# A change to a kernel

A Trainium2 kernel in Tile. Each change is traced through the code before it is run; then its result is given, and at the end why.

## The inputs

From the reference program:

~~~python
D_MODEL = 1024
BATCH = 1
SEQ = 512
DEPTH = 2
N_MEM = 256
HEAD_DIM = 64
MIX_WIDTH = D_MODEL
MEM_HEADS = 4
MEM_WIDTH = MEM_HEADS * HEAD_DIM
MAIN_WIDTH = MIX_WIDTH - MEM_WIDTH
SB_HEADS = MAIN_WIDTH // HEAD_DIM
CONV_WIDTH = 3
D_FF = -(-8 * D_MODEL // (3 * 256)) * 256
N_A_LAYERS = DEPTH // 2
N_B_LAYERS = DEPTH - N_A_LAYERS
BLOCK_Q = 128
EPS = 1e-6
kernel_name = "shortconv_stickbreaking_yoco_hybrid"
_drawn_inputs = setup_inputs
def setup_inputs(seed: int = 0) -> dict:
    key = jax.random.key(seed)
    ks = jax.random.split(key, 16)
    f32 = jnp.float32
    def nrm(k, shape, fan_in):
        return jax.random.normal(k, shape, f32) * (fan_in ** -0.5)
    def gain(k, shape):
        return jnp.ones(shape, f32) + 0.02 * jax.random.normal(k, shape, f32)
    x = jax.random.normal(ks[0], (BATCH, SEQ, D_MODEL), f32)
    mem = jax.random.normal(ks[1], (BATCH, N_MEM, D_MODEL), f32)
    return {
        "x": x,
        "mem": mem,
        "mix_norm": gain(ks[2], (DEPTH, D_MODEL)),
        "a_in": nrm(ks[3], (N_A_LAYERS, D_MODEL, 3 * MAIN_WIDTH + MEM_WIDTH), D_MODEL),
        "conv_w": nrm(ks[4], (N_A_LAYERS, CONV_WIDTH, MAIN_WIDTH), CONV_WIDTH),
        "b_in": nrm(ks[5], (N_B_LAYERS, D_MODEL, MAIN_WIDTH + MEM_WIDTH), D_MODEL),
        "kv_norm": gain(ks[6], (D_MODEL,)),
        "w_kv_shared": nrm(ks[7], (D_MODEL, 2 * MAIN_WIDTH), D_MODEL),
        "w_mem_kv": nrm(ks[8], (DEPTH, D_MODEL, 2 * MEM_WIDTH), D_MODEL),
        "w_o": nrm(ks[9], (DEPTH, MIX_WIDTH, D_MODEL), MIX_WIDTH),
        "ffn_norm": gain(ks[10], (DEPTH, D_MODEL)),
        "w_gate": nrm(ks[11], (DEPTH, D_MODEL, D_FF), D_MODEL),
        "w_up": nrm(ks[12], (DEPTH, D_MODEL, D_FF), D_MODEL),
        "w_down": nrm(ks[13], (DEPTH, D_FF, D_MODEL), D_FF),
        "mem_norm": gain(ks[14], (D_MODEL,)),
        "final_norm": gain(ks[15], (D_MODEL,)),
    }
def setup_inputs(seed=0):
    import zlib
    import numpy as np
    out = dict(_drawn_inputs(seed))
    spreads = {}
    factors = {'kv_norm': 19.279, 'ffn_norm': 3.429, 'mem_norm': 8.0, 'final_norm': 8.218}
    for name, (base, spread) in spreads.items():
        noise = np.random.default_rng([zlib.crc32(name.encode()), seed]).standard_normal(out[name].shape)
        drawn = base * np.exp(spread * noise) if base else spread * noise
        out[name] = __import__('jax').numpy.asarray(drawn.astype(out[name].dtype))
    for name, factor in factors.items():
        out[name] = (out[name] * factor).astype(out[name].dtype)
    return out
~~~

## The kernel

This version passes the check below. Parts that the changes do not touch are left out, as marked.

~~~python
import heapq
from contextlib import ExitStack
import concourse.bass as bass
import concourse.tile as tile
from concourse import mybir
from concourse.masks import make_identity
from concourse._compat import with_exitstack
F32 = mybir.dt.float32
F32R = mybir.dt.float32r
BF16 = mybir.dt.bfloat16
AF = mybir.ActivationFunctionType
ALU = mybir.AluOpType
AX = mybir.AxisListType
P = 128
D = 1024
S = 512
NT = S // P
KT = D // P
M = 256
NM = M // P
HD = 64
MAIN = 768
MEMW = 256
PAIRS = MAIN // P
CONV = 3
EPS = 1e-6
SCALE = 0.125
HI, LO = 0, 1
A_BUFS = 25
W_BUFS = 9
RAW_BUFS = 2
T_BUFS = 9
BIG_BUFS = 2
FF_GROUPS = ((0, 4), (4, 8), (8, 11))
SEVEN = FF_GROUPS[:2]
TAIL = 3
WARM = 14, 28
STICK_PACE = 4900
MEM_PACE = 12000, 10000
TURN_PACE = 600
LAG_OUT = 8000
LAG_OUT_LATE = 6000
LAG_DOWN = 8000
LAG_MEM = 6000
LAG_NEXT = 3000
LAG_SECOND = 3000
TURN_AFTER = 2
SUM_AFTER = 5
class Lanes:
    def __init__(self):
        self.now = 0
        self.heap = []
        self.n = 0
        self.live = set()
    def spawn(self, gen, after=0):
        self.n += 1
        self.live.add(gen)
        heapq.heappush(self.heap, (self.now + after, self.n, gen))
        return gen
    def step(self, gen):
        try:
            return next(gen)
        except StopIteration:
            self.live.discard(gen)
            return None
    def pump(self):
        while self.heap and self.heap[0][0] <= self.now:
            due, n, gen = heapq.heappop(self.heap)
            wait = self.step(gen)
            if wait is not None:
                heapq.heappush(self.heap, (max(due + wait, self.now - 2000), n, gen))
    def finish(self, *gens):
        for gen in gens:
            while gen in self.live:
                self.step(gen)
        self.heap = [e for e in self.heap if e[2] in self.live]
        heapq.heapify(self.heap)
    def until(self, gen, ready):
        while not ready():
            assert gen in self.live
            self.step(gen)
@with_exitstack
def trunk(ctx: ExitStack, tc: tile.TileContext, x, mem, mix_norm, a_in, conv_w, b_in,
          kv_norm, w_kv_shared, w_mem_kv, w_o, ffn_norm, w_gate, w_up, w_down,
          mem_norm, final_norm, out):
    nc = tc.nc
    lanes = Lanes()
    const = ctx.enter_context(tc.tile_pool(name="const", bufs=1))
    wpool = ctx.enter_context(tc.tile_pool(name="wpool", bufs=2))
    apool = ctx.enter_context(tc.tile_pool(name="apool", bufs=A_BUFS))
    tpool = ctx.enter_context(tc.tile_pool(name="tpool", bufs=T_BUFS))
    small = ctx.enter_context(tc.tile_pool(name="small", bufs=8))
    ps = ctx.enter_context(tc.tile_pool(name="ps", bufs=4, space=bass.MemoryType.PSUM))
    def slot(shape, dtype, name):
        return apool.tile(shape, dtype, tag="a", name=name)
    def t2(shape, dtype, name):
        return tpool.tile(shape, dtype, tag="t2", name=name)
    def acc(name):
        return ps.tile([P, 512], F32, tag="acc", name=name, bufs=4)
    def att(name):
        return ps.tile([P, 512], F32, tag="att", name=name, bufs=4)
    def mm(dst, a, b, start, stop):
        nc.tensor.matmul(dst, a, b, start=start, stop=stop)
        n = 1
        for d in dst.shape[1:]:
            n *= d
        lanes.now += n
    def transpose(dst, src, idn):
        keep(nc.tensor.transpose(dst, src, idn))
        lanes.now += P
    ordered = [True]
    def keep(ins):
        if ordered[0]:
            tc.keep_in_program_order(ins)
    def hi_of(dst, src):
        keep(nc.scalar.activation(dst, src, AF.Copy))
    def lo_of(dst, src, hi):
        keep(nc.vector.tensor_tensor(dst, src, hi.bitcast(F32), ALU.subtract))
    nw = [0]
    def raw_tile(shape):
        nw[0] += 1
        return wpool.tile(shape, F32, tag="raw", name=f"raw{nw[0]}", bufs=RAW_BUFS)
    def big_tile(shape, dtype, name):
        return wpool.tile(shape, dtype, tag="big", name=name, bufs=BIG_BUFS)
    def split(raw, nk, n):
        nw[0] += 1
        h = wpool.tile([P, nk, n], F32R, tag="w", name=f"wh{nw[0]}", bufs=W_BUFS)
        l = wpool.tile([P, nk, n], F32R, tag="w", name=f"wl{nw[0]}", bufs=W_BUFS)
        hi_of(h, raw)
        lo_of(l, raw, h)
        return h, l
    def load_cols(w, c0, parts=1):
        raw = raw_tile([P, KT, 256])
        n = 256 // parts
        for i in range(parts):
            nc.sync.dma_start(raw[:, :, i * n:(i + 1) * n],
                              w[:, c0 + i * n:c0 + (i + 1) * n].rearrange("(k p) c -> p k c", p=P))
        return raw
    def cols(w, c0, raw=None):
        raw = load_cols(w, c0) if raw is None else raw
        return [lambda h=h: split(raw[:, :, h * P:(h + 1) * P], KT, P) for h in range(2)]
    def rows(w, pieces, c0, n):
        for i in range(0, len(pieces), 2):
            two = pieces[i:i + 2]
# ... lines 145 to 155 left out
    xt = [const.tile([P, D], F32, name=f"x{t}") for t in range(NT)]
    def load_x(t):
        nc.sync.dma_start(xt[t], x[0, t * P:(t + 1) * P, :])
    ident = const.tile([P, P], F32, name="ident")
    make_identity(nc, ident)
    minus_half = const.tile([P, 1], F32, name="minus_half")
    nc.gpsimd.memset(minus_half, -0.5)
    m_rows = const.tile([16, P], F32, name="m_rows")
# ... lines 164 to 170 left out
    NP = 50
    p_rows = const.tile([NP, P], F32, name="p_rows")
# ... lines 173 to 177 left out
    def warm_up(n):
        for i in range(n):
            transpose(warm[:, i % 4 * P:(i % 4 + 1) * P], ident, ident)
    def columns(src, n, name):
        b = att(f"tr_{name}")
        transpose(b[:, :n], src, ident[:n, :n])
        c = const.tile([P, n], F32, name=name)
        keep(nc.vector.tensor_copy(c, b[:, :n]))
        return c
# ... lines 187 to 190 left out
    def load_table(func, after):
        nc.scalar.activation(small.tile([P, 1], F32, tag="table", name=f"table_{func}"), after, func)
    def sum_tile(name):
        return small.tile([P, 2], F32, tag="ss", name=f"ss_{name}")
    def square_sum(ss, xrow, hf, name, dve=False):
        row = xrow[:, hf * 512:(hf + 1) * 512]
        junk = tpool.tile([P, 512], BF16, tag="junk", name=f"junk_{name}{hf}", bufs=2)
        if dve:
            keep(nc.vector.scalar_tensor_tensor(junk, row, 1.0 / D, row, ALU.mult, ALU.mult,
                                                accum_out=ss[:, hf:hf + 1]))
        else:
            keep(nc.scalar.activation(junk, row, AF.Square, scale=1.0 / 32.0, accum_out=ss[:, hf:hf + 1]))
    def rstd_of(ss, name):
        m = small.tile([P, 1], F32, tag="ms", name=f"ms_{name}")
        keep(nc.vector.tensor_scalar(m, ss[:, 0:1], ss[:, 1:2], EPS, ALU.add, ALU.add))
        r = small.tile([P, 1], F32, tag="rstd", name=f"rstd_{name}")
        nc.gpsimd.tensor_tensor(r, m, minus_half, ALU.pow)
        return r
    class Feat:
        def __init__(self, name, width):
            self.per = 1024 // width
            self.name = name
            self.t = [[slot([P, self.per, width], F32R, f"{name}{hl}{g}")
                       for g in range(KT // self.per)] for hl in "hl"]
        def at(self, kt, hl, lo, hi):
            return self.t[hl][kt // self.per][:, kt % self.per, lo:hi]
    class Normed:
        def __init__(self, into, lag, paired=False):
            self.into, self.lag, self.paired = into, lag, paired
            self.name = into[0][0].name
            self.xn = {}
            self.chains = []
        def add(self, t, src, r):
            xn = slot([P, D], F32, f"xn_{self.name}{t}")
            keep(nc.vector.tensor_scalar(xn[:, 0:512], src[:, 0:512], r, None, ALU.mult))
            keep(nc.scalar.activation(xn[:, 512:D], src[:, 512:D], AF.Copy, scale=r))
            self.xn[t] = xn
            if t % 2:
                after = self.lag + (LAG_SECOND if t > 1 else 0)
                self.chains.append([lanes.spawn(g, after + i * LAG_NEXT)
                                    for i, g in enumerate(self.turn(t // 2))])
        def turn(self, tp):
            two = [self.xn.pop(2 * tp + u) for u in range(2)]
            banks = []
            def split(i, g):
                feat, gain = self.into[i]
                parts = []
                for j in range(2):
                    k = 2 * g + j
                    parts.append([feat.at(k, hl, tp * 256, (tp + 1) * 256) for hl in (HI, LO)]
                                 + [banks[g][:, j * 256:(j + 1) * 256], gain[:, k:k + 1]])
                for group in ([parts] if self.paired else [[p] for p in parts]):
                    for h, _, src, gc in group:
                        keep(nc.scalar.activation(h, src, AF.Copy, scale=gc))
                    for h, l, src, gc in group:
                        keep(nc.vector.scalar_tensor_tensor(l, src, gc, h.bitcast(F32), ALU.mult, ALU.subtract))
            def first():
                for g in range(KT // 2):
                    b = att(f"tr_{self.name}{tp}{g}")
                    banks.append(b)
                    for j in range(2):
                        for u in range(2):
                            transpose(b[:, (2 * j + u) * P:(2 * j + u + 1) * P],
                                      two[u][:, (2 * g + j) * P:(2 * g + j + 1) * P], ident)
                    split(0, g)
                    if g < KT // 2 - 1:
                        yield TURN_PACE
            def other(i):
                for g in range(KT // 2):
                    split(i, g)
                    yield TURN_PACE
            return [first()] + [other(i) for i in range(1, len(self.into))]
    def three(dst, a, b, first, last):
        mm(dst, a(HI), b(HI), first, False)
        mm(dst, a(HI), b(LO), False, False)
        mm(dst, a(LO), b(HI), False, last)
    def by_feature(dst, w, feat, lo, hi, steps=None):
        if steps is not None:
            for n, (k, a, b) in enumerate(steps):
                mm(dst, w[a][:, k, :], feat.at(k, b, lo, hi), n == 0, n == 3 * KT - 1)
            return
        for k in range(KT):
            three(dst, lambda hl: w[hl][:, k, :], lambda hl: feat.at(k, hl, lo, hi), k == 0, k == KT - 1)
            lanes.pump()
    def as_they_come(i):
        two = lambda g, a, b: [(k, a, b) for k in (2 * g, 2 * g + 1)]
        G = range(KT // 2)
        if i:
            return ([s for g in G for s in two(g, HI, HI) + two(g, HI, LO)] +
                    [s for g in G for s in two(g, LO, HI)])
        steps = []
        for g in range(KT // 2 + 1):
            steps += (two(g, HI, HI) + two(g, LO, HI) if g < KT // 2 else []) + (two(g - 1, HI, LO) if g else [])
        return steps
    class Opening:
        def __init__(self, make, first, second):
            self.make = make
            self.first, self.second = first, second
        def prepare(self):
            self.gets = self.first() + self.second()
            self.w = [get() for get in self.gets[:2]]
        def run(self, feat, chains, order=lambda i: None):
            banks = []
            for s0, s1, need in ((0, 256, chains[0]), (256, 512, chains[1])):
                lanes.finish(need[0])
                for i in range(4):
                    if i == len(self.w):
                        self.w.append(self.gets[i]())
                    if i == len(banks):
                        banks.append(self.make(i))
                    by_feature(banks[i][:, s0:s1], self.w[i], feat, s0, s1, order(i) if s0 == 0 else None)
            return banks
    def by_token(w, pieces, c0, n, lhs, ntok, name, done, tail=1):
        banks = [acc(f"{name}{t}") for t in range(ntok)]
        got = []
        nk = sum(len(p) for p in pieces)
        at = 0
        for i, (kts, wp) in enumerate(rows(w, pieces, c0, n)):
            got.append((at, kts, wp))
            at += len(kts)
            if i >= len(pieces) - tail and i != len(pieces) - 1:
                continue
            for t in range(ntok):
                for a, ks, (wh, wl) in got:
                    for j, k in enumerate(ks):
                        three(banks[t][:, :n], lambda hl: lhs(k, hl, t), lambda hl: (wh, wl)[hl][:, j, :],
                              a + j == 0, a + j == nk - 1)
                        lanes.pump()
                if i == len(pieces) - 1:
                    done(t, banks[t])
            got = []
    def normed(t, src, into, name, dve):
        ss = sum_tile(name)
        for hf in range(2):
            square_sum(ss, src, hf, name, dve[hf])
        into.add(t, src, rstd_of(ss, name))
# ... lines 327 to 330 left out
    for t in range(2):
        for hf in range(2):
            square_sum(ss01[t], xt[t], hf, f"x{t}", hf == 1)
        r01.append(rstd_of(ss01[t], f"x{t}"))
    for t in range(2):
        nx.add(t, xt[t], r01[t])
    first = Opening(lambda i: acc(f"pa{i}"), lambda: cols(a_in[0], 3 * MAIN, first_raw[0]),
                    lambda: cols(a_in[0], MAIN, first_raw[1]))
    first.gets = first.first() + first.second()
    first.w = [first.gets[0]()]
    lanes.finish(*nx.chains[0])
    first.w.append(first.gets[1]())
    ss23 = {t: sum_tile(f"x{t}") for t in range(2, NT)}
    for t in range(2, NT):
        for hf in range(2):
            square_sum(ss23[t], xt[t], hf, f"x{t}", hf == 1)
    for t in range(2, NT):
        r = rstd_of(ss23[t], f"x{t}")
        first.w.append(first.gets[t]())
        nx.add(t, xt[t], r)
    ordered[0] = False
    memt = [slot([P, D], F32, f"mem{m}") for m in range(NM)]
    for m in range(NM):
        nc.sync.dma_start(memt[m], mem[0, m * P:(m + 1) * P, :])
    p_cols = columns(p_rows, NP, "p_cols")
    g_ffn = [p_cols[:, 0:8], p_cols[:, 8:16]]
    g_kv, cw, g_mem = p_cols[:, 16:24], p_cols[:, 24:42], p_cols[:, 42:50]
    banks = first.run(hmix, nx.chains, as_they_come)
    memT = Feat("memT", M)
    nm = Normed([(memT, g_mem)], LAG_MEM)
    for m in range(NM):
        normed(m, memt[m], nm, f"m{m}", (False, False))
    def queries(b, name):
        q = slot([P, 2, S], F32R, name)
        for hh in range(2):
            r = hh * HD
            own, other = slice(r, r + HD), slice(HD - r, P - r)
            nc.scalar.activation(q[own, hh, :], b[own, :], AF.Copy, scale=SCALE)
            nc.vector.scalar_tensor_tensor(q[other, hh, :], b[own, :], SCALE, q[own, hh, :].bitcast(F32),
                                           ALU.mult, ALU.subtract)
        return q
    def keys(b, kd, kl):
        for hh in range(2):
            r = hh * HD
            own, other = slice(r, r + HD), slice(HD - r, P - r)
            hi_of(kd[own, hh, :], b[own, :])
            hi_of(kd[other, hh, :], b[own, :])
            lo_of(kl[own, hh, :], b[own, :], kd[own, hh, :])
    def scores_of(dst, q, hh, t, kd, kl):
        mm(dst, q[:, hh, t * P:(t + 1) * P], kd, True, False)
        mm(dst, q[:, hh, t * P:(t + 1) * P], kl, False, True)
    def zero_rows(kl):
        for hh in range(2):
            nc.gpsimd.memset(kl[HD - hh * HD:P - hh * HD, hh, :].bitcast(F32), 0.0)
    def mem_kv(layer):
        mk = []
        mv = slot([P, 2, 4, 2, HD], F32R, f"mv{layer}")
        w = w_mem_kv[layer]
        for c, get in enumerate(cols(w, 0)):
            b = acc(f"mk{layer}{c}")
            by_feature(b[:, :M], get(), memT, 0, M)
            k = slot([P, 4, M], F32R, f"mk{layer}{c}")
            zero_rows(k[:, 2:4, :])
            keys(b[:, :M], k[:, 0:2, :], k[:, 2:4, :])
            mk.append(k)
        def done(t, b):
            src = b[:, :MEMW].rearrange("p (h d) -> p h d", h=4)
            hi_of(mv[:, t, :, HI, :], src)
            lo_of(mv[:, t, :, LO, :], src, mv[:, t, :, HI, :])
        by_token(w, [[0, 1, 2, 3], [4, 5, 6, 7]], MEMW, MEMW,
                 lambda k, hl, t: memT.at(k, hl, t * P, (t + 1) * P), NM, f"mv{layer}", done)
        return mk, mv
    def stacked_pv(pv, r, yf, name):
        tmp = t2([P, S], F32, f"pv_{name}")
        nc.scalar.activation(tmp[r:r + HD, :], pv[HD:P, :], AF.Copy)
        nc.vector.tensor_tensor(yf[r:r + HD, :], pv[0:HD, :], tmp[r:r + HD, :], ALU.add)
    def split_y(yf, name):
        y = slot([P, 2, S], F32R, name)
        hi_of(y[:, HI, :], yf)
        lo_of(y[:, LO, :], yf, y[:, HI, :])
        return y
    def mem_attention(qs, layer, ys, pace):
        mk, mv = mkv[layer]
        prob, pT, yfs = {}, {}, {}
        def scores(head, tp):
            pair, nm = head // 2, f"{layer}{head}{tp}"
            sc = att(f"sc{nm}")
            for u in range(2):
                t = 2 * tp + u
# ... lines 420 to 422 left out
            mx = small.tile([P, 2], F32, tag="mx", name=f"mx{nm}")
            nc.vector.tensor_reduce(mx, sc3, axis=AX.X, op=ALU.max, negate=True)
            pr = t2([P, 2, M], F32, f"pr{nm}")
            sm = small.tile([P, 2], F32, tag="sm", name=f"sm{nm}")
            for u in range(2):
                nc.scalar.activation(pr[:, u, :], sc3[:, u, :], AF.Exp, bias=mx[:, u:u + 1],
                                     accum_out=sm[:, u:u + 1])
            rs = small.tile([P, 2], F32, tag="rs", name=f"rs{nm}")
            nc.vector.reciprocal(rs, sm)
            for u in range(2):
                nc.vector.tensor_scalar(pr[:, u, :], pr[:, u, :], rs[:, u:u + 1], None, ALU.mult)
            prob[head, tp] = pr
            if (head, tp) == (3, 1):
# ... lines 436 to 478 left out
    for cc in range(3):
# ... lines 480 to 492 left out
        for c, get in enumerate(cols(a_in[0], 2 * MAIN + cc * 256)):
# ... lines 494 to 501 left out
            for k in range(1, CONV):
                nc.vector.scalar_tensor_tensor(cv, cu[:, k:k + S], cw[:, 6 * k + f:6 * k + f + 1], cv,
                                               ALU.mult, ALU.add)
        for c, get in enumerate(cols(a_in[0], cc * 256)):
            f = 2 * cc + c
            b = acc(f"bg{f}")
            by_feature(b, get(), hmix, 0, S)
            nc.vector.tensor_tensor(cg[c], b, cg[c], ALU.mult)
            ymain[f] = split_y(cg[c], f"ya{f}")
        if cc == 0:
            lanes.finish(*nm.chains[0])
            mkv.append(mem_kv(0))
            mat = lanes.spawn(mem_attention(qma, 0, ym, MEM_PACE[0]))
        if cc == 1:
            mkv.append(mem_kv(1))
    lanes.finish(mat)
    def residual(t, hf, b, ss, name):
        part = xt[t][:, hf * 512:(hf + 1) * 512]
        nc.vector.tensor_tensor(part, b, part, ALU.add)
        if ss is not None:
            square_sum(ss[t], xt[t], hf, f"{name}{t}")
    def sums(name):
        return [sum_tile(f"{name}{t}") for t in range(NT)]
    def ylhs(ys):
        return lambda k, hl, t: ys(k)[:, hl, t * P:(t + 1) * P]
    def out_proj(layer, ys, then):
        ss = sums(f"sso{layer}")
        for hf in range(2):
            def done(t, b):
                residual(t, hf, b, ss, f"o{layer}")
                if hf == 1:
                    then(t, rstd_of(ss[t], f"o{layer}{t}"))
            by_token(w_o[layer], [[6, 7], [0, 1], [2, 3], [4, 5]], hf * 512, 512, ylhs(ys), NT,
                     f"o{layer}{hf}", done, tail=TAIL if hf else 1)
    def out_proj_late(layer, ys, last, opening, then):
        for hf in range(2):
            by_token(w_o[layer], [[6, 7], [0, 1], [2, 3]], hf * 512, 512, ylhs(ys), NT,
                     f"o{layer}{hf}", lambda t, b: residual(t, hf, b, None, f"oa{layer}"))
        wp = [list(rows(w_o[layer], [[4, 5]], hf * 512, 512))[0][1] for hf in range(2)]
        last()
        opening.prepare()
        ss = sums(f"sso{layer}")
        for t in range(NT):
            for hf in range(2):
                b = acc(f"ol{layer}{t}{hf}")
                for j, k in enumerate((4, 5)):
                    three(b, lambda hl: ylhs(ys)(k, hl, t), lambda hl: wp[hf][hl][:, j, :], j == 0, j == 1)
                    lanes.pump()
                residual(t, hf, b, ss, f"ob{layer}")
            then(t, rstd_of(ss[t], f"o{layer}{t}"))
    def ffn_opening(layer):
        held = {}
        def first():
            held["g"], held["u"] = cols(w_gate[layer], 0), cols(w_up[layer], 0)
            return [held["g"][0], held["u"][0]]
        return Opening(lambda i: att(f"gu{layer}{i}"), first, lambda: [held["g"][1], held["u"][1]])
    def seven_lhs(even, odd, name):
        h0, h1 = slice(0, 256), slice(256, 512)
        sub = lambda dst, a, b: nc.vector.tensor_tensor(dst, a, b, ALU.subtract)
        diff = t2([P, S], F32, f"ns_{name}")
        n4 = t2([P, 256], F32, f"n4_{name}")
        sub(diff[:, h0], even[:, h1], odd[:, h1])
        sub(diff[:, h1], even[:, h0], even[:, h1])
        sub(even[:, h1], even[:, h0], diff[:, h0])
        sub(n4, odd[:, h0], even[:, h1])
        o, e, d = (split_y(v, f"{name}{n}") for v, n in ((odd, "o"), (even, "e"), (diff, "d")))
        n = slot([P, 2, 256], F32R, f"{name}n")
        hi_of(n[:, HI, :], n4)
        lo_of(n[:, LO, :], n4, n[:, HI, :])
        home = {"A11": (e, 0), "A12": (o, 0), "A22": (o, 1), "N1": (d, 0), "S3": (d, 1), "S2": (e, 1),
                "N4": (n, 0)}
        def at(operand, hl, t):
            y, hf = home[operand]
            return y[:, hl, hf * 256 + t * P:hf * 256 + (t + 1) * P]
        return at
    def seven_products(w, g0, lhs, name):
        n = len(lhs)
        rows4 = w[2 * g0 * P:2 * (g0 + n) * P, :].rearrange("(c two p) n -> p c two n", two=2, p=P)
        def block(i, j):
            return rows4[:, :, i, j * 512:(j + 1) * 512]
        def load(raw, first, second=None):
            tc.keep_in_program_order(nc.sync.dma_start(raw, block(*first)))
            if second is not None:
                tc.keep_in_program_order(nc.gpsimd.dma_start(raw, block(*second), accum_op=ALU.add))
            return raw
        def product(make, operand, raw):
            banks = [make(f"{operand}_{name}{t}") for t in range(2)]
            for c in range(0, n, 2):
                wp = split(raw[:, c:c + 2, :], 2, 512)
                for j in range(2):
                    for t in range(2):
                        three(banks[t], lambda hl: lhs[c + j](operand, hl, t), lambda hl: wp[hl][:, j, :],
                              c + j == 0, c + j == n - 1)
                        lanes.pump()
            return banks
        def copies(banks):
            held = [t2([P, S], F32, f"v_{name}{t}") for t in range(2)]
            for t in range(2):
                nc.scalar.activation(held[t], banks[t], AF.Copy)
            return held
        def plus(dst, raw):
            for c in range(0, n, 2):
                nc.vector.tensor_tensor(dst[:, c:c + 2, :], dst[:, c:c + 2, :], raw[:, c:c + 2, :], ALU.add)
        def onto(t, hf, v, op=ALU.add):
            part = xt[t][:, hf * 512:(hf + 1) * 512]
            nc.vector.tensor_tensor(part, part, v, op)
        shape = [P, n, 512]
        r1 = load(big_tile(shape, F32, f"b11_{name}"), (0, 0))
        r2 = load(big_tile(shape, F32, f"t1_{name}"), (0, 0), (0, 1))
        r3 = load(raw_tile(shape), (0, 1), (1, 1))
        v = copies(product(acc, "A11", r1))
        for t in range(2):
            onto(t, 0, v[t])
        u = copies(product(acc, "N1", r2))
        b3 = product(att, "S3", r3)
        plus(r1, r3)
        b2 = product(att, "S2", r1)
        w = [t2([P, S], F32, f"w_{name}{t}") for t in range(2)]
        for t in range(2):
            nc.vector.tensor_tensor(v[t], b2[t], v[t], ALU.subtract)
            nc.vector.tensor_tensor(w[t], b3[t], v[t], ALU.subtract)
        r4 = load(big_tile(shape, F32, f"b21_{name}"), (1, 0))
        b = product(acc, "A12", r4)
        for t in range(2):
            onto(t, 0, b[t])
        r5 = load(raw_tile(shape), (1, 1))
        plus(r1, r4)
        b = product(acc, "N4", r5)
        for t in range(2):
            onto(t, 1, b[t])
        b = product(att, "A22", r1)
        for t in range(2):
            onto(2 + t, 0, b[t])
        left = []
        for t in range(2):
            left += [lambda t=t: onto(t, 1, v[t])]
        for t in range(2):
            left += [lambda t=t: onto(t, 1, u[t]), lambda t=t: onto(2 + t, 1, u[t])]
        for t in range(2):
            left += [lambda t=t: onto(2 + t, 0, w[t]), lambda t=t: onto(2 + t, 1, w[t], ALU.subtract)]
        return left
    def ffn(layer, h, chains, opening, then, half=lambda t, hf: None):
        ss = sums(f"ssf{layer}")
        pending = []
        for g0, g1 in FF_GROUPS:
            hid = {}
            seven = (g0, g1) in SEVEN
            for c in range(g0, g1):
                if c == 0:
                    banks = opening.run(h, chains)
                else:
                    gg = cols(w_gate[layer], c * 256)
                    uu = cols(w_up[layer], c * 256)
                for i in range(2):
                    f = 2 * c + i
                    if c == 0:
                        bg, bu = banks[2 * i:2 * i + 2]
                    else:
                        bg, bu = att(f"g{layer}{f}"), att(f"u{layer}{f}")
                        wg, wu = gg[i](), uu[i]()
                        by_feature(bg, wg, h, 0, S)
                        by_feature(bu, wu, h, 0, S)
                    sg = t2([P, S], F32, f"sg{layer}{f}")
                    nc.scalar.activation(sg, bg, AF.Silu)
                    nc.vector.tensor_tensor(sg, sg, bu, ALU.mult)
                    for add in pending[:3]:
                        add()
                    del pending[:3]
                    if not seven:
                        hid[f] = split_y(sg, f"hid{layer}{f}")
                    elif i == 0:
                        even = sg
                    else:
                        hid[c] = seven_lhs(even, sg, f"hid{layer}{c}")
            if seven:
                pending += seven_products(w_down[layer], g0, [hid[c] for c in range(g0, g1)], f"d{layer}{g0}")
                continue
            last = g1 == 11
            for hf in range(2):
                def done(t, b):
                    residual(t, hf, b, ss if last else None, f"f{layer}{g0}")
                    if last:
                        half(t, hf)
                    if last and hf == 1:
                        then(t, rstd_of(ss[t], f"f{layer}{t}"))
                by_token(w_down[layer], [[2 * c, 2 * c + 1] for c in range(g0, g1)], hf * 512, 512,
                         ylhs(lambda k: hid[k]), NT, f"d{layer}{g0}{hf}", done, tail=TAIL if last and hf else 1)
    def ys(k):
        return ymain[k] if k < PAIRS else ym[k - PAIRS]
    h = Feat("hffn0", S)
    nh = Normed([(h, g_ffn[0])], LAG_OUT)
    opening = ffn_opening(0)
    def to_ffn(t, r):
        nh.add(t, xt[t], r)
        if t == 1:
            opening.prepare()
    out_proj(0, ys, to_ffn)
    hq = Feat("hmix1", S)
    hkv = Feat("hkv", S)
    nq = Normed([(hq, g_mix[1]), (hkv, g_kv)], LAG_DOWN)
    def both_norms(t, r):
        nq.add(t, xt[t], r)
        if t == 1:
            first.prepare()
    first = Opening(lambda i: acc(f"pb{i}"), lambda: cols(b_in[0], MAIN), lambda: cols(b_in[0], 0))
    ffn(0, h, nh.chains, opening, both_norms)
    key_lo = []
    for i in range(BIG_BUFS):
        two = big_tile([P, 2, 2, S], F32R, f"kl{i}")
        key_lo += [two[:, j] for j in range(2)]
    for kl in key_lo:
        zero_rows(kl)
    qs = [None] * PAIRS
    ks = [None] * PAIRS
    vs = {}
    ymain = [None] * PAIRS
    ym = []
    def values(g4):
        def done(t, b):
            if t % 2 == 0:
                vs[g4, t // 2] = slot([P, 2, 4, 2, HD], F32R, f"v{g4}{t}")
            dst = vs[g4, t // 2][:, t % 2]
            src = b[:, :256].rearrange("p (h d) -> p h d", d=HD)
            hi_of(dst[:, :, HI, :], src)
            lo_of(dst[:, :, LO, :], src, dst[:, :, HI, :])
        by_token(w_kv_shared, [[0, 1, 2, 3], [4, 5, 6, 7]], MAIN + g4 * 256, 256,
                 lambda k, hl, t: hkv.at(k, hl, t * P, (t + 1) * P), NT, f"v{g4}", done)
    def value(t, head, both):
        v = vs[head // 4, t // 2][:, t % 2, head % 4]
        return v.rearrange("p a d -> p (a d)") if both else v[:, HI, :]
    def causal(block, fill):
        nc.gpsimd.affine_select(out=block, in_=block, pattern=[[-1, P]], compare_op=ALU.is_gt,
                                fill=fill, base=0, channel_multiplier=1)
    def stick(pace):
        weight, aT, pvs, yfs = {}, {}, {}, {}
        def weigh(p, hh, i):
            q, (kd, kl) = qs[p], ks[p]
            n, nm = (i + 1) * P, f"{p}{hh}{i}"
            z = att(f"z{nm}")[:, :n]
            scores_of(z, q, hh, i, kd[:, hh, :n], kl[:, hh, :n])
            sn = t2([P, S], F32, f"sn{nm}")
            sp = t2([P, S], F32, f"sp{nm}")
            nc.scalar.activation(sn[:, :n], z, AF.Sigmoid, scale=-1.0)
            causal(sn[:, i * P:n], 1.0)
            nc.scalar.activation(sp[:, :n], z, AF.Sigmoid)
            causal(sp[:, i * P:n], 0.0)
            back = sn[:, 1:n][:, ::-1]
            nc.vector.tensor_tensor_scan(back, back, back, 1.0, ALU.mult, ALU.bypass)
            nc.vector.tensor_tensor(sp[:, :n - 1], sp[:, :n - 1], sn[:, 1:n], ALU.mult)
            weight[p, hh, i] = sp
            if (p, hh, i) == (PAIRS - 1, 1, NT - 1):
                load_table(AF.Silu, sp[:, n - 1:n])
        def turn(p, hh, i):
            n, u, nm = (i + 1) * P, i % 2, f"{p}{hh}{i}"
            if u == 0:
                aT[p, hh, i // 2] = [slot([P, 4, 256], F32R, f"aT{hl}{nm}") for hl in "hl"]
            sp = weight.pop((p, hh, i))
            b = att(f"at{nm}")
            for j in range(i + 1):
                transpose(b[:, j * P:(j + 1) * P], sp[:, j * P:(j + 1) * P], ident)
            src = b[:, :n].rearrange("p (j c) -> p j c", j=i + 1)
            dst = [a[:, 0:i + 1, u * P:(u + 1) * P] for a in aT[p, hh, i // 2]]
            hi_of(dst[HI], src)
            lo_of(dst[LO], src, dst[HI])
        def weighted(p, hh, ip):
# ... lines 767 to 777 left out
            if ip == 1:
                stacked_pv(pvs.pop(head), r, yfs[p], f"s{head}")
                if hh == 1:
                    ymain[p] = split_y(yfs.pop(p), f"ys{p}")
        steps = [(p, hh, i) for p in range(PAIRS) for hh in range(2) for i in range(NT)]
        N = len(steps)
        for n in range(N + SUM_AFTER):
            if n < N:
                while ks[steps[n][0]] is None:
                    yield 1000
                weigh(*steps[n])
            if 0 <= n - TURN_AFTER < N:
                turn(*steps[n - TURN_AFTER])
            if 0 <= n - SUM_AFTER < N and steps[n - SUM_AFTER][2] % 2:
                p, hh, i = steps[n - SUM_AFTER]
                weighted(p, hh, i // 2)
            yield int(pace * (steps[min(n, N - 1)][2] + 1) / 2.5)
    banks = first.run(hq, nq.chains)
    for chain in nq.chains:
        lanes.finish(*chain)
    mat = lanes.spawn(mem_attention([queries(banks[c], f"qm_b{c}") for c in range(2)], 1, ym, MEM_PACE[1]))
    for p in range(2):
        qs[p] = queries(banks[2 + p], f"q{p}")
    for c2 in range(1, 3):
        for c, get in enumerate(cols(b_in[0], c2 * 256)):
            b = acc(f"q{c2}{c}")
            by_feature(b, get(), hq, 0, S)
            qs[2 * c2 + c] = queries(b, f"q{2 * c2 + c}")
    for c2 in range(3):
        values(c2)
        if c2 == 0:
            lanes.finish(mat)
        for c, get in enumerate(cols(w_kv_shared, c2 * 256)):
            b = acc(f"k{c2}{c}")
            by_feature(b, get(), hkv, 0, S)
            p = 2 * c2 + c
            kd = slot([P, 2, S], F32R, f"kd{p}")
            kl = key_lo[p % len(key_lo)]
            keys(b, kd, kl)
            ks[p] = kd, kl
            if p == 1:
                sticks = lanes.spawn(stick(STICK_PACE))
    def ys_late(k):
        if k < PAIRS:
            lanes.until(sticks, lambda: ymain[k] is not None)
        return ys(k)
    h = Feat("hffn1", S)
    nh = Normed([(h, g_ffn[1])], LAG_OUT_LATE)
    opening = ffn_opening(1)
    out_proj_late(1, ys_late, lambda: lanes.finish(sticks), opening,
                  lambda t, r: nh.add(t, xt[t], r))
    g_final = slot([P, D], F32, "g_final")
    nc.sync.dma_start(g_final, final_norm.partition_broadcast(P))
    xg = {}
    def gained(t, hf):
        if hf == 0:
            xg[t] = slot([P, D], F32, f"out{t}")
        c = slice(hf * 512, (hf + 1) * 512)
        nc.vector.tensor_tensor(xg[t][:, c], xt[t][:, c], g_final[:, c], ALU.mult)
    def finish(t, r):
        o = xg[t]
        nc.vector.tensor_scalar(o[:, 512:D], o[:, 512:D], r, None, ALU.mult)
        nc.scalar.activation(o[:, 0:512], o[:, 0:512], AF.Copy, scale=r)
        for c in (slice(512, D), slice(0, 512)):
            nc.sync.dma_start(out[0, t * P:(t + 1) * P, c], o[:, c])
    ffn(1, h, nh.chains, opening, finish, gained)
_INS = ["x", "mem", "mix_norm", "a_in", "conv_w", "b_in", "kv_norm", "w_kv_shared", "w_mem_kv",
        "w_o", "ffn_norm", "w_gate", "w_up", "w_down", "mem_norm", "final_norm"]
def kernel(**inputs):
    import numpy as _np
    import concourse.bacc as _bacc
    import concourse.tile as _tile
    from concourse import mybir as _mybir
    from concourse.bass_utils import run_bass_kernel_spmd as _run
    nc = _bacc.Bacc("TRN2", target_bir_lowering=False, num_devices=1)
    arrays, args = {}, []
    for name in _INS:
        a = _np.ascontiguousarray(inputs[name])
        arrays[f"in_{name}_dram"] = a
        args.append(nc.dram_tensor(f"in_{name}_dram", a.shape, _mybir.dt.from_np(a.dtype),
                                   kind="ExternalInput").ap())
    args.append(nc.dram_tensor("out_0_dram", (1, S, D), F32, kind="ExternalOutput").ap())
    with _tile.TileContext(nc) as tc:
        trunk(tc, *args)
    r = _run(nc, [arrays], core_ids=[0])
    return r.results[0]["out_0_dram"]
~~~

## The check

Each version is built for the chip and then run in the instruction-level simulator with its race detector on. The run must end, and the outputs must be finite and agree with the reference within bounds. A version can fail by a data race, a semaphore race, a deadlock, NaN or inf, wrong values, a read of memory that it has not written, or a refusal by the build. The simulator fills memory that was never written with NaN and refuses most reads of bytes that still belong to an earlier tile. Tile gives a tile its slot at its first write; tiles of one tag take their slots in the order in which the code first writes them, while other ready work may be reordered; a deadlock over slots is found when the kernel is built.

## Change 1, to the kernel above

~~~diff
--- before.py
+++ after.py
@@ -32,7 +32,6 @@
 T_BUFS = 9
 BIG_BUFS = 2
 FF_GROUPS = ((0, 4), (4, 8), (8, 11))
-SEVEN = FF_GROUPS[:2]
 TAIL = 3
 WARM = 14, 28
 STICK_PACE = 4900
@@ -379,9 +378,11 @@
     def scores_of(dst, q, hh, t, kd, kl):
         mm(dst, q[:, hh, t * P:(t + 1) * P], kd, True, False)
         mm(dst, q[:, hh, t * P:(t + 1) * P], kl, False, True)
-    def zero_rows(kl):
+    def zero_rows(kl, late=False):
         for hh in range(2):
-            nc.gpsimd.memset(kl[HD - hh * HD:P - hh * HD, hh, :].bitcast(F32), 0.0)
+            ins = nc.gpsimd.memset(kl[HD - hh * HD:P - hh * HD, hh, :].bitcast(F32), 0.0)
+            if late:
+                tc.keep_in_program_order(ins)
     def mem_kv(layer):
         mk = []
         mv = slot([P, 2, 4, 2, HD], F32R, f"mv{layer}")
@@ -555,8 +556,8 @@
             held["g"], held["u"] = cols(w_gate[layer], 0), cols(w_up[layer], 0)
             return [held["g"][0], held["u"][0]]
         return Opening(lambda i: att(f"gu{layer}{i}"), first, lambda: [held["g"][1], held["u"][1]])
-    def seven_lhs(even, odd, name):
-        h0, h1 = slice(0, 256), slice(256, 512)
+    def seven_lhs(even, odd, last, name):
+        h0, h1 = (slice(256 * (i ^ last), 256 * (i ^ last) + 256) for i in range(2))
         sub = lambda dst, a, b: nc.vector.tensor_tensor(dst, a, b, ALU.subtract)
         diff = t2([P, S], F32, f"ns_{name}")
         n4 = t2([P, 256], F32, f"n4_{name}")
@@ -572,47 +573,74 @@
                 "N4": (n, 0)}
         def at(operand, hl, t):
             y, hf = home[operand]
-            return y[:, hl, hf * 256 + t * P:hf * 256 + (t + 1) * P]
+            c = (h0, h1)[hf].start if y is not n else 0
+            return y[:, hl, c + t * P:c + (t + 1) * P]
         return at
-    def seven_products(w, g0, lhs, name):
-        n = len(lhs)
-        rows4 = w[2 * g0 * P:2 * (g0 + n) * P, :].rearrange("(c two p) n -> p c two n", two=2, p=P)
-        def block(i, j):
-            return rows4[:, :, i, j * 512:(j + 1) * 512]
-        def load(raw, first, second=None):
-            tc.keep_in_program_order(nc.sync.dma_start(raw, block(*first)))
-            if second is not None:
-                tc.keep_in_program_order(nc.gpsimd.dma_start(raw, block(*second), accum_op=ALU.add))
+    class Blocks:
+        def __init__(self, w, g0, lhs, name):
+            self.lhs, self.name, self.n = lhs, name, len(lhs)
+            self.rows4 = w[2 * g0 * P:2 * (g0 + self.n) * P, :].rearrange("(c two p) n -> p c two n", two=2, p=P)
+            self.shape = [P, self.n, 512]
+        def load(self, raw, first, *more):
+            tc.keep_in_program_order(nc.sync.dma_start(raw, self.block(*first)))
+            for of in more:
+                self.more(raw, of)
             return raw
-        def product(make, operand, raw):
-            banks = [make(f"{operand}_{name}{t}") for t in range(2)]
-            for c in range(0, n, 2):
-                wp = split(raw[:, c:c + 2, :], 2, 512)
-                for j in range(2):
-                    for t in range(2):
-                        three(banks[t], lambda hl: lhs[c + j](operand, hl, t), lambda hl: wp[hl][:, j, :],
-                              c + j == 0, c + j == n - 1)
-                        lanes.pump()
+        def more(self, raw, of):
+            tc.keep_in_program_order(nc.gpsimd.dma_start(raw, self.block(*of), accum_op=ALU.add))
+        def block(self, i, j):
+            return self.rows4[:, :, i, j * 512:(j + 1) * 512]
+        def pieces(self, raw):
+            n = self.n
+            return ((c, split(raw[:, c:min(c + 2, n), :], min(2, n - c), 512)) for c in range(0, n, 2))
+        def product(self, make, operand, pieces, by_tile=None):
+            banks = []
+            n = self.n
+            def piece(c, wp, t):
+                for j in range(min(2, n - c)):
+                    three(banks[t], lambda hl: self.lhs[c + j](operand, hl, t), lambda hl: wp[hl][:, j, :],
+                          c + j == 0, c + j == n - 1)
+                    lanes.pump()
+            if by_tile is not None:
+                pieces = list(pieces)
+                for t in range(2):
+                    banks.append(make(f"{operand}_{self.name}{t}"))
+                    for c, wp in pieces:
+                        piece(c, wp, t)
+                    by_tile(t, banks[t])
+                return
+            for t in range(2):
+                banks.append(make(f"{operand}_{self.name}{t}"))
+            for c, wp in pieces:
+                for t in range(2):
+                    piece(c, wp, t)
             return banks
-        def copies(banks):
-            held = [t2([P, S], F32, f"v_{name}{t}") for t in range(2)]
+        def copies(self, banks, what):
+            held = [t2([P, S], F32, f"{what}_{self.name}{t}") for t in range(2)]
             for t in range(2):
                 nc.scalar.activation(held[t], banks[t], AF.Copy)
             return held
-        def plus(dst, raw):
-            for c in range(0, n, 2):
-                nc.vector.tensor_tensor(dst[:, c:c + 2, :], dst[:, c:c + 2, :], raw[:, c:c + 2, :], ALU.add)
-        def onto(t, hf, v, op=ALU.add):
-            part = xt[t][:, hf * 512:(hf + 1) * 512]
-            nc.vector.tensor_tensor(part, part, v, op)
-        shape = [P, n, 512]
+    def plus(dst, raw):
+        for c in range(0, dst.shape[1], 2):
+            nc.vector.tensor_tensor(dst[:, c:c + 2, :], dst[:, c:c + 2, :], raw[:, c:c + 2, :], ALU.add)
+    def x_part(t, hf):
+        return xt[t][:, hf * 512:(hf + 1) * 512]
+    def onto(t, hf, v, op=ALU.add):
+        nc.vector.tensor_tensor(x_part(t, hf), x_part(t, hf), v, op)
+    def dma_onto(t, hf, v):
+        tc.keep_in_program_order(nc.gpsimd.dma_start(x_part(t, hf), v, accum_op=ALU.add))
+    def seven_products(w, g0, lhs, name):
+        s = Blocks(w, g0, lhs, name)
+        load, shape = s.load, s.shape
+        def product(make, operand, raw, by_tile=None):
+            return s.product(make, operand, s.pieces(raw), by_tile)
         r1 = load(big_tile(shape, F32, f"b11_{name}"), (0, 0))
         r2 = load(big_tile(shape, F32, f"t1_{name}"), (0, 0), (0, 1))
         r3 = load(raw_tile(shape), (0, 1), (1, 1))
-        v = copies(product(acc, "A11", r1))
+        v = s.copies(product(acc, "A11", r1), "v")
         for t in range(2):
             onto(t, 0, v[t])
-        u = copies(product(acc, "N1", r2))
+        u = s.copies(product(acc, "N1", r2), "u")
         b3 = product(att, "S3", r3)
         plus(r1, r3)
         b2 = product(att, "S2", r1)
@@ -640,12 +668,61 @@
         for t in range(2):
             left += [lambda t=t: onto(2 + t, 0, w[t]), lambda t=t: onto(2 + t, 1, w[t], ALU.subtract)]
         return left
-    def ffn(layer, h, chains, opening, then, half=lambda t, hf: None):
+    def last_products(w, g0, lhs, name, ss, half, then, prepare):
+        s = Blocks(w, g0, lhs, name)
+        load, shape = s.load, s.shape
+        def product(make, operand, raw, by_tile=None):
+            return s.product(make, operand, s.pieces(raw), by_tile)
+        def finished(t, hf):
+            square_sum(ss[t], xt[t], hf, f"{name}{t}")
+            half(t, hf)
+            if hf == 1:
+                then(t, rstd_of(ss[t], f"{name}{t}"))
+        r1 = load(big_tile(shape, F32, f"t2_{name}"), (0, 0), (0, 1), (1, 1))
+        r2 = load(big_tile(shape, F32, f"t3_{name}"), (0, 1), (1, 1))
+        r3 = load(raw_tile(shape), (0, 0))
+        r4 = load(raw_tile(shape), (1, 0))
+        v = s.copies(product(acc, "S2", r1), "v")
+        s.more(r1, (1, 0))
+        b3 = product(att, "S3", r2)
+        load(r2, (0, 0), (0, 1))
+        b = product(acc, "A11", r3)
+        r5 = load(raw_tile(shape), (1, 1))
+        w = [t2([P, S], F32, f"w_{name}{t}") for t in range(2)]
+        for t in range(2):
+            nc.vector.tensor_tensor(v[t], v[t], b[t], ALU.subtract)
+            nc.vector.tensor_tensor(w[t], b3[t], v[t], ALU.subtract)
+            dma_onto(t, 0, w[t])
+            dma_onto(2 + t, 1, v[t])
+        for t in range(2):
+            onto(2 + t, 0, b[t])
+        for t in range(2):
+            onto(t, 1, w[t], ALU.subtract)
+        def c21(t, b):
+            onto(t, 0, b)
+            finished(t, 0)
+        def c22(t, b):
+            u = t2([P, S], F32, f"u_{name}{t}")
+            onto(t, 1, b)
+            finished(t, 1)
+            nc.scalar.activation(u, b, AF.Copy)
+            dma_onto(2 + t, 1, u)
+        def c1(t, hf, b):
+            onto(2 + t, hf, b)
+            finished(2 + t, hf)
+        product(att, "A22", r1, c21)
+        product(acc, "N1", r2, c22)
+        p4, p5 = list(s.pieces(r4)), list(s.pieces(r5))
+        prepare()
+        for t, b in enumerate(s.product(att, "A12", p4)):
+            c1(t, 0, b)
+        s.product(acc, "N4", p5, lambda t, b: c1(t, 1, b))
+    def ffn(layer, h, chains, opening, then, prepare=lambda: None, half=lambda t, hf: None):
         ss = sums(f"ssf{layer}")
         pending = []
         for g0, g1 in FF_GROUPS:
             hid = {}
-            seven = (g0, g1) in SEVEN
+            last = g1 == FF_GROUPS[-1][1]
             for c in range(g0, g1):
                 if c == 0:
                     banks = opening.run(h, chains)
@@ -667,25 +744,15 @@
                     for add in pending[:3]:
                         add()
                     del pending[:3]
-                    if not seven:
-                        hid[f] = split_y(sg, f"hid{layer}{f}")
-                    elif i == 0:
+                    if i == 0:
                         even = sg
                     else:
-                        hid[c] = seven_lhs(even, sg, f"hid{layer}{c}")
-            if seven:
-                pending += seven_products(w_down[layer], g0, [hid[c] for c in range(g0, g1)], f"d{layer}{g0}")
-                continue
-            last = g1 == 11
-            for hf in range(2):
-                def done(t, b):
-                    residual(t, hf, b, ss if last else None, f"f{layer}{g0}")
-                    if last:
-                        half(t, hf)
-                    if last and hf == 1:
-                        then(t, rstd_of(ss[t], f"f{layer}{t}"))
-                by_token(w_down[layer], [[2 * c, 2 * c + 1] for c in range(g0, g1)], hf * 512, 512,
-                         ylhs(lambda k: hid[k]), NT, f"d{layer}{g0}{hf}", done, tail=TAIL if last and hf else 1)
+                        hid[c] = seven_lhs(even, sg, last, f"hid{layer}{c}")
+            lhs = [hid[c] for c in range(g0, g1)]
+            if not last:
+                pending += seven_products(w_down[layer], g0, lhs, f"d{layer}{g0}")
+            else:
+                last_products(w_down[layer], g0, lhs, f"d{layer}{g0}", ss, half, then, prepare)
     def ys(k):
         return ymain[k] if k < PAIRS else ym[k - PAIRS]
     h = Feat("hffn0", S)
@@ -701,16 +768,14 @@
     nq = Normed([(hq, g_mix[1]), (hkv, g_kv)], LAG_DOWN)
     def both_norms(t, r):
         nq.add(t, xt[t], r)
-        if t == 1:
-            first.prepare()
     first = Opening(lambda i: acc(f"pb{i}"), lambda: cols(b_in[0], MAIN), lambda: cols(b_in[0], 0))
-    ffn(0, h, nh.chains, opening, both_norms)
+    ffn(0, h, nh.chains, opening, both_norms, first.prepare)
     key_lo = []
     for i in range(BIG_BUFS):
         two = big_tile([P, 2, 2, S], F32R, f"kl{i}")
         key_lo += [two[:, j] for j in range(2)]
     for kl in key_lo:
-        zero_rows(kl)
+        zero_rows(kl, True)
     qs = [None] * PAIRS
     ks = [None] * PAIRS
     vs = {}
@@ -830,7 +895,7 @@
     nc.sync.dma_start(g_final, final_norm.partition_broadcast(P))
     xg = {}
     def gained(t, hf):
-        if hf == 0:
+        if t not in xg:
             xg[t] = slot([P, D], F32, f"out{t}")
         c = slice(hf * 512, (hf + 1) * 512)
         nc.vector.tensor_tensor(xg[t][:, c], xt[t][:, c], g_final[:, c], ALU.mult)
@@ -840,7 +905,7 @@
         nc.scalar.activation(o[:, 0:512], o[:, 0:512], AF.Copy, scale=r)
         for c in (slice(512, D), slice(0, 512)):
             nc.sync.dma_start(out[0, t * P:(t + 1) * P, c], o[:, c])
-    ffn(1, h, nh.chains, opening, finish, gained)
+    ffn(1, h, nh.chains, opening, finish, half=gained)
 _INS = ["x", "mem", "mix_norm", "a_in", "conv_w", "b_in", "kv_norm", "w_kv_shared", "w_mem_kv",
         "w_o", "ffn_norm", "w_gate", "w_up", "w_down", "mem_norm", "final_norm"]
 def kernel(**inputs):
~~~

### Trace

1. The diff, in order.
- `SEVEN` goes.
- `zero_rows` gets `late`, which keeps two gpsimd memsets in program order.
- `seven_lhs` gets `last`, which swaps token halves `h0` and `h1`; `at` follows them.
- Class `Blocks` takes `load`, `more`, `pieces`, `product` and `copies`, and allows odd `n`. `plus`, `onto`, `x_part` and `dma_onto` move out or are new.
- `last_products` handles group (8, 11), using tags big, raw, w, t2, banks acc and att, and `xt`.
- `ffn` gets `prepare`; every group now uses `seven_lhs`.
- `both_norms` loses its prepare call; `first.prepare` is passed instead. The kl memsets use `late=True`.
- `gained` tests `t not in xg`; the last call passes `half=gained`.

2. Halves. With `last=True`, `i ^ last` gives 1 then 0, so h0 is tokens 256..511 and h1 is 0..255. Every difference in `seven_lhs` is written in h0 and h1, so A11, A12 now mean tiles 2, 3, and A21, A22 mean tiles 0, 1. `c = (h0, h1)[hf].start if y is not n else 0`: A11 at t=1 reads 384..511, and A22 at t=0 reads 0..127. N4 lives in a 256-wide tile and reads 0..255. With `last=False` the starts are 0 and 256, as before.

3. Do the products give A·B? The operands are N1=A21-A22, S3=A11-A21, S2=A11-A21+A22 and N4=A12-S2. Loads: r1=B11+B12+B22, later +B21; r2=B12+B22, later reloaded as B11+B12; r3=B11, r4=B21, r5=B22.
 - v=S2·T2-A11·B11, which is A11(B12+B22)+(A22-A21)(B11+B12+B22). w=S3·T3-v.
 - C21 = w + A22·T4 reduces to A21·B11+A22·B21; it goes to `xt[t]` half 0.
 - C22 = N1·T1 - w reduces to A21·B12+A22·B22; `onto(t, 1, w[t], ALU.subtract)` and c22 supply it.
 - C12 = N4·B22+v+u reduces to A11·B12+A12·B22; `dma_onto(2 + t, 1, v[t])`, `dma_onto(2 + t, 1, u)` and c1 supply it.
 - C11 = A11·B11+A12·B21, from `onto(2 + t, 0, b[t])` and c1.
 All four land in the swapped tiles.

4. Is a row finished before its norm is taken? Tile t, half 0 has w and A22·T4 before `finished(t, 0)`; half 1 has -w and N1·T1 before `finished(t, 1)`. Tile 2+t, half 1 gets v, then u from c22, then N4 before `finished(2 + t, 1)`. The earlier group leaves 2+4+4=10 pending adds; the last group runs 3×2 iterations of three, 18 in capacity, so all are emitted before `last_products`. `then` follows both halves, and `xg[t]` receives both halves before `finish`.

5. Odd n. For n=3, `pieces` yields c=0 with two rows and c=2 with `min(2, n - c)`=1, so the second pair is [P,1,512]. `piece` runs j=0,1 then j=0; start falls on c+j=0's first matmul, stop on c+j=2's last. Row slice 2048..2815 holds three pairs of 128 and ends at D_FF. With `by_tile`, `list(pieces)` keeps both pairs for t=0 and t=1, four w tiles.

6. Big and raw slots. r1 and r2 take both big slots. `s.more(r1, (1, 0))` follows S2's splits in code, and `load(r2, (0, 0), (0, 1))` follows S3's, so each is a write after read on the same tile, which Tile tracks. r3 and r4 take both raws; r5 is written after A11 has split r3. The two raws of `first.prepare` follow `p4, p5 = list(...)`, whose splits free r4 and r5. kl0 and kl1 follow the last reads of r1 and r2. No kept load waits for something behind it.

7. Tag w, nine slots: can `prepare` block? p4 and p5 hold 8 tiles, and prepare wants 4. One fits; three wait until A12's matmuls release p4, and those are later in the code. A12 needs only the o tiles, p4 and two acc banks (A11's, freed by the subtract and `onto`), none produced by prepare. Other ready work may go ahead, and `mm` is not kept, so A12 runs and 4+4=8 fit. This closes.

8. Tag a, 25 slots. Outside tiles during ffn(0) are mk twice and mv, 3; h is 8. A four-wide group adds 16, 27 in all, more than 25. Resolution: the last d and n can wait, since N1 and S3 each stop holding one w pair (4), S2 needs 4 more, 8 of 9, and S2 can then finish and free four e tiles. The new group needs only 8+3+12=23, so it does not even need that. After N1 the e and d tiles are free. A12 is 9216 units, and LAG_DOWN 8000 starts hq's turn near its end; hkv's is due at 11000. Before xn2 at 13824 the live set is 3+3+16, plus one, 23. In ffn(1), g_final, 12 hid and 4 out tiles make 17.

9. Tags t2 and PSUM. t2 holds v, w, u, 6 of 9, with sg, diff and n4 of c=10 releasable before. acc: S2 two, A11 two; N1 takes S2's after the copies, A12 takes A11's, N4 takes N1's. att: S3 two, A22 two, and turns reuse freed ones. In c22 the bank is read by vector then by scalar; Tile serialises two engines on a bank.

10. New DMA adds. `nc.gpsimd.dma_start(x_part(t, hf), v, accum_op=ALU.add)` is SBUF to SBUF, fp32, issued from gpsimd; the Trainium skill's DMA page puts accumulation on that path only, and both sides are SBUF, not PSUM. u is first copied out of PSUM by scalar. Each element is named once per DMA.
 The same page warns that an accumulate beside another access to the same bytes loses writes unless the earlier semaphore is waited on. `load` now puts two accumulates back to back on r1, and v's and u's adds share a slice. Each is a read and write of a tracked tile, so Tile's dependency brings the wait; its DMA processors are separate clocks. That depends on Tile treating the destination as an ordinary write, as the vector adds between do too.

11. Names. `w` is rebound to a list only after `Blocks` has taken its rows. `first` is bound before `first.prepare` is passed; run later finds `len(self.w)` 2. `dst.shape` on a tile is already used by `mm`. Vector ops with PSUM have one PSUM input each: `b[t]`, `b3[t]` or `b`. The kept memsets wait on big slots whose readers are all earlier.

12. Weighing. No certain fault is found: algebra, token halves and slot counts hold. The riskiest new access is the pair of consecutive gpsimd accumulates on r1 and on `xt[2+t]` half 1, closed by Tile's tracking of writes to the same tile. Next is w pressure around `prepare`, closed by A12's independence. The forecast is a pass.

Verdict before the run: it passes the check (chance of passing: 83 in 100).

### Result

The version passed the check.

## Why change 1 passed

A near version deadlocked:

~~~text
DeadlockException: Deadlock detected!
Tile raw166_4488 (needed by I-4489, InstDMACopy from kernel.py::135) is waiting for a slot of tag 'raw' of pool 'wpool' (bufs=2); all of that tag's slots are held by raw154_4293, raw161_4386.
If the tiles on a line above must be live at the same time, raise bufs= for their tag or give some of them another tag.
  line 924, in kernel: with _tile.TileContext(nc) as tc:
~~~

From that version to this one (the hunks that bear on the fault; 2 others are left out):

~~~diff
--- before.py
+++ after.py
@@ -591,5 +591,8 @@
         def block(self, i, j):
             return self.rows4[:, :, i, j * 512:(j + 1) * 512]
-        def product(self, make, operand, raw, by_tile=None):
+        def pieces(self, raw):
+            n = self.n
+            return ((c, split(raw[:, c:min(c + 2, n), :], min(2, n - c), 512)) for c in range(0, n, 2))
+        def product(self, make, operand, pieces, by_tile=None):
             banks = []
             n = self.n
@@ -599,20 +602,15 @@
                           c + j == 0, c + j == n - 1)
                     lanes.pump()
-            def halves(c):
-                return split(raw[:, c:min(c + 2, n), :], min(2, n - c), 512)
-            def bank(t):
-                banks.append(make(f"{operand}_{self.name}{t}"))
             if by_tile is not None:
-                wps = [(c, halves(c)) for c in range(0, n, 2)]
+                pieces = list(pieces)
                 for t in range(2):
-                    bank(t)
-                    for c, wp in wps:
+                    banks.append(make(f"{operand}_{self.name}{t}"))
+                    for c, wp in pieces:
                         piece(c, wp, t)
                     by_tile(t, banks[t])
                 return
             for t in range(2):
-                bank(t)
-            for c in range(0, n, 2):
-                wp = halves(c)
+                banks.append(make(f"{operand}_{self.name}{t}"))
+            for c, wp in pieces:
                 for t in range(2):
                     piece(c, wp, t)
@@ -669,7 +669,9 @@
             left += [lambda t=t: onto(2 + t, 0, w[t]), lambda t=t: onto(2 + t, 1, w[t], ALU.subtract)]
         return left
-    def last_products(w, g0, lhs, name, ss, half, then):
+    def last_products(w, g0, lhs, name, ss, half, then, prepare):
         s = Blocks(w, g0, lhs, name)
-        load, product, shape = s.load, s.product, s.shape
+        load, shape = s.load, s.shape
+        def product(make, operand, raw, by_tile=None):
+            return s.product(make, operand, s.pieces(raw), by_tile)
         def finished(t, hf):
             square_sum(ss[t], xt[t], hf, f"{name}{t}")
@@ -706,14 +708,15 @@
             nc.scalar.activation(u, b, AF.Copy)
             dma_onto(2 + t, 1, u)
-        def c1(hf):
-            def done(t, b):
-                onto(2 + t, hf, b)
-                finished(2 + t, hf)
-            return done
+        def c1(t, hf, b):
+            onto(2 + t, hf, b)
+            finished(2 + t, hf)
         product(att, "A22", r1, c21)
         product(acc, "N1", r2, c22)
-        product(att, "A12", r4, c1(0))
-        product(acc, "N4", r5, c1(1))
-    def ffn(layer, h, chains, opening, then, half=lambda t, hf: None):
+        p4, p5 = list(s.pieces(r4)), list(s.pieces(r5))
+        prepare()
+        for t, b in enumerate(s.product(att, "A12", p4)):
+            c1(t, 0, b)
+        s.product(acc, "N4", p5, lambda t, b: c1(t, 1, b))
+    def ffn(layer, h, chains, opening, then, prepare=lambda: None, half=lambda t, hf: None):
         ss = sums(f"ssf{layer}")
         pending = []
@@ -750,5 +753,5 @@
                 pending += seven_products(w_down[layer], g0, lhs, f"d{layer}{g0}")
             else:
-                last_products(w_down[layer], g0, lhs, f"d{layer}{g0}", ss, half, then)
+                last_products(w_down[layer], g0, lhs, f"d{layer}{g0}", ss, half, then, prepare)
     def ys(k):
         return ymain[k] if k < PAIRS else ym[k - PAIRS]
@@ -766,8 +769,6 @@
     def both_norms(t, r):
         nq.add(t, xt[t], r)
-        if t == 1:
-            first.prepare()
     first = Opening(lambda i: acc(f"pb{i}"), lambda: cols(b_in[0], MAIN), lambda: cols(b_in[0], 0))
-    ffn(0, h, nh.chains, opening, both_norms)
+    ffn(0, h, nh.chains, opening, both_norms, first.prepare)
     key_lo = []
     for i in range(BIG_BUFS):
~~~

The easiest place to break was the raw tag, with two slots. Across A22 and N1, r4 and r5 hold both. In the near version c22's `finished(1, 1)` reached `both_norms`, whose `if t == 1: first.prepare()` asked for a raw while neither had been split.

The counter `nw` confirms this. With r4 as raw154, the six splits of S2, S3 and A11 bring r5 to raw161. Four more for A22 and N1 make the next tile raw166, prepare's first load. The message names those three.

Tile's order per tag, a stated rule of the check, closes the cycle. Prepare's w tiles were written earlier in the code than those of r4 and r5, so these splits had to come after prepare's. Prepare's splits needed raw166, and raw166 needed both splits of r4 or both of r5, since only then is that raw's slot released. The message gives the slot wait; the w half of the cycle is read from the code.

This version writes `p4, p5 = list(s.pieces(r4)), list(s.pieces(r5))` before `prepare()`. Those eight w tiles come first and free both raws. Prepare's four then exceed nine by three, but A12 and N4 need no later w tile and release theirs.

The trace in hindsight. Step 6 decided it: it puts prepare's two raws after the splits that free r4 and r5. Step 7 adds the w count, 8 plus 4 against 9.

False: step 7, "two acc banks (A11's, freed by the subtract and `onto`)", since the code has `s.product(att, "A12", p4)`. Step 9, "A12 takes A11's, N4 takes N1's": A12 uses att, so A11's two acc banks are the ones free for N4 while N1 holds the other two. Neither changes the outcome.

Step 8's escape from 27 tiles against 25 slots relied on an assumed interleaving; the build settles that no slot deadlock exists. Step 10's reliance on Tile ordering the accumulating DMAs holds in the simulator; on a chip it is not run.

To carry over. When a change moves a prefetch that shares a two-slot staging tag and a split tag, check that enough of the staged tiles still holding a slot are split in the code, before the prefetch writes its first tile of the split tag, to free the slots that its own splits wait for.
